# A change to a kernel

A Trainium2 kernel in raw Bass. Each change is traced through the code before it is run; then its result is given, and at the end why.

## The inputs

From the reference program:

~~~python
D_MODEL = 1024
BATCH = 1
SEQ = 512
DEPTH = 2
N_A = DEPTH // 2
N_B = DEPTH - N_A
HEAD_DIM = 64
MIX_WIDTH = D_MODEL
MEM_HEADS = 4
MEM_WIDTH = MEM_HEADS * HEAD_DIM
MEM_LEN = 256
CONV_CH = MIX_WIDTH - MEM_WIDTH
CONV_K = 3
NSA_HEADS = CONV_CH // HEAD_DIM
NSA_KV_GROUPS = 2
NSA_HPG = NSA_HEADS // NSA_KV_GROUPS
N_BRANCH = 3
NSA_Q_WIDTH = NSA_HEADS * HEAD_DIM
NSA_GATE_WIDTH = NSA_HEADS * N_BRANCH
CMP_LEN = 32
CMP_STRIDE = 16
CMP_HIDDEN = 256
SEL_BLOCK = 64
SEL_TOPK = 16
N_LOCAL_SEL = 2
WINDOW = 512
Q_BLOCK = 128
REL_BUCKETS = 32
REL_MAX_DIST = 1024
FF_DIM = 4 * D_MODEL
EPS = 1e-6
NEG = -1e30
FORCE_SCORE = 1e4
N_MIXERS = 2
N_MLA_LAYERS = (DEPTH + 1) // 2
N_DIFF_LAYERS = DEPTH // 2
MLA_NOPE = 128
MLA_ROPE = 64
MLA_V = 128
MLA_HEADS = D_MODEL // MLA_V
MLA_Q_LORA = 384
MLA_KV_LORA = 256
MLA_ROPE_THETA = 10000.0
DIFF_HEAD_DIM = 64
DIFF_HEADS = D_MODEL // (2 * DIFF_HEAD_DIM)
DIFF_ROT_DIM = DIFF_HEAD_DIM // 4
ROPE_THETA = 500000.0
D_FF = 4 * D_MODEL
def setup_inputs(seed=0):
    out = dict(first_inputs(seed))
    for name, value in second_inputs(seed + 1).items():
        if name != "x":
            out[name + "_2"] = value
    return out
def setup_inputs(seed=0):
    import zlib
    import numpy as np
    out = dict(_drawn_inputs(seed))
    spreads = {}
    factors = {'b_q_gain': 7.32,
     'kv_norm': 2.912,
     'k_gain': 7.903,
     'cmp_pos': 3.498,
     'mem_norm': 7.072,
     'mem_q_gain': 8.0,
     'mem_k_gain': 8.0,
     'mla_q_norm_2': 8.0,
     'mla_kv_norm_2': 8.0,
     'diff_lambda_q1_2': 3.583,
     'diff_lambda_q2_2': 8.0,
     'diff_lambda_k2_2': 8.0,
     'diff_subln_2': 21.617}
    for name, (base, spread) in spreads.items():
        noise = np.random.default_rng([zlib.crc32(name.encode()), seed]).standard_normal(out[name].shape)
        drawn = base * np.exp(spread * noise) if base else spread * noise
        out[name] = __import__('jax').numpy.asarray(drawn.astype(out[name].dtype))
    for name, factor in factors.items():
        out[name] = (out[name] * factor).astype(out[name].dtype)
    return out
~~~

## The kernel

This version passes the check below. Parts that the changes do not touch are left out, as marked.

~~~python
from contextlib import ExitStack
import math
import numpy as np
import concourse.bass as bass
from concourse import mybir
F32 = mybir.dt.float32
F32R = mybir.dt.float32r
I32 = mybir.dt.int32
ALU = mybir.AluOpType
ACT = mybir.ActivationFunctionType
P = 128
D = 1024
KT = D // P
S = 512
QT = S // P
MEM = 256
HD = 64
# ... lines 18 to 20 left out
BR = 3
NC_ = 31
# ... lines 23 to 25 left out
CW = 256
YR = 4
# ... lines 28 to 32 left out
RMS_EPS, LN_EPS = 1e-6, 1e-5
# ... lines 34 to 36 left out
DIFF_SCALE = 64 ** -0.5
# ... lines 38 to 42 left out
def columns(rows):
    at, n = {}, 0
    for name, k in rows:
        at[name] = n
# ... lines 47 to 49 left out
COL_B, N_B = columns(ROWS_B)
class At:
    def __init__(self, fixed, i=None, per=0):
        if isinstance(i, int):
            fixed, i, per = fixed + i * per, None, 0
        self.fixed, self.i, self.per = fixed, i, per
    def __add__(self, k):
        return At(self.fixed + k, self.i, self.per)
    def __sub__(self, k):
        return self + -k
    @property
    def v(self):
        return self.fixed if self.i is None else self.i * self.per + self.fixed
    def slot(self, n):
        assert self.per % n == 0
        return self.fixed % n
# ... lines 66 to 81 stand in the diff
    ("norm_a", dict(Q=8, G=1, M=8)), ("a_in", dict(C=10, T=20, Q=2, G=2, M=6)),
    ("out0", dict(C=4, T=8)), ("norm_f0", dict(Q=8, G=1, M=8)), ("mlp0", dict(C=32, T=64, M=32)),
    ("norm_kv", dict(Q=8, G=1, M=8)), ("kv", dict(C=3, T=6, Q=2, G=2)),
    ("cmp", dict(M=4, C=4, T=6, Q=1, G=1)), ("norm_b", dict(Q=8, G=1, M=8)),
    ("b_in", dict(C=5, T=9, Q=8, G=8)), ("bias_c", dict(T=12)), ("out1", dict(C=4, T=8)),
    ("norm_f1", dict(Q=8, G=1, M=8)), ("mlp1", dict(C=32, T=64, M=32)),
    ("split2", dict(M=8)), ("mla_a", dict(C=4, T=6, Q=5, G=2, M=5)),
    ("mla_b", dict(C=5, T=28)), ("rope_mla", dict(T=5)), ("out2", dict(C=4, T=8)),
# ... lines 90 to 95 left out
def bases():
    out, at = {}, dict(C=0, T=0, M=0, Q=0, G=0, L=0)
# ... lines 98 to 104 left out
PIECES = {}
# ... lines 106 to 121 left out
def landed(c):
    done = sum(16 * PIECES.get(k, 1) for k in range(c.fixed % 2, c.fixed + 1, 2))
    return done if c.i is None else c.i * (8 * c.per) + done
def program(nc, a, stop=None):
    ctx = ExitStack()
    with ctx:
        def sem(name):
            return ctx.enter_context(nc.semaphore(name))
        offset = [nc.sbuf_base + (-nc.sbuf_base) % 64]
        def sb(name, shape, dt, at=None):
# ... lines 132 to 137 left out
        X, _ = sb("x", [P, KT, S], F32)
        HH, h_at = sb("operand_hi", [P, KT, S], F32R)
        HL, _ = sb("operand_lo", [P, KT, S], F32R)
        SC, _ = sb("scratch", [P, 16, S], F32, at=h_at)
        FH, f_at = sb("mixed_hi", [P, KT, S], F32R)
        FL, _ = sb("mixed_lo", [P, KT, S], F32R)
        raw, _ = sb("raw_weights", [P, 2, SLOT], F32)
        WH, _ = sb("weights_hi", [P, 2, SLOT], F32R)
        WL, _ = sb("weights_lo", [P, 2, SLOT], F32R)
        arena, _ = sb("arena", [P, 24, S], F32)
        mem_k, _ = sb("mem_k", [P, 2, 2, MEM], F32)
# ... lines 149 to 151 left out
        SF, _ = sb("scratch_mixed", [P, 16, S], F32, at=f_at)
        w2s, _ = sb("compress_w2", [P, 2, 2, HD], F32)
        lam_in, _ = sb("lambda_in", [P, 4, HD], F32)
        sq, _ = sb("square", [P, 2, S], F32)
        rt, _ = sb("rstd", [P, 2, S], F32)
        ident, _ = sb("ident", [P, P], F32)
# ... lines 158 to 162 left out
        eps, _ = sb("eps", [P, 2], F32)
        gates, _ = sb("gates", [P, QT, 36], F32)
        small, _ = sb("small", [P, 160], F32)
        kc, _ = sb("kc", [P, 32], F32)
        vc, _ = sb("vc", [32, 2, HD], F32)
        cst, _ = sb("constant_columns", [P, 8], F32)
        lamt, _ = sb("lambda_columns", [P, 4], F32)
        assert offset[0] <= 229344 - 64, offset[0]
        pg = [ctx.enter_context(nc.psum_tensor(f"product{i}", [P, S], F32)) for i in range(2)]
        ST = [ctx.enter_context(nc.psum_tensor(f"stat{i}", [P, S], F32)) for i in range(2)]
        PS = [ctx.enter_context(nc.psum_tensor(f"scores{i}", [P, S], F32)) for i in range(2)]
        PT = [ctx.enter_context(nc.psum_tensor(f"turned{i}", [P, S], F32)) for i in range(2)]
        PO = ST
        vec_rows = nc.dram_tensor("bias_scratch", [NH, 2048], F32, kind="Internal").ap()
        QMEM0, QMEM1, QN, KS, KW, VSW, BIAS_E = 8, 6, 0, 8, 9, 10, 12
        const_loaded = sem("const_loaded")
# ... lines 179 to 215 left out
        dve_step = Tally(sem("dve_step"))
        stored = sem("stored")
        gainA = lambda name, k: colA[:, COL_A[name] + k:COL_A[name] + k + 1]
        gainB = lambda name, k=0: colB[:, COL_B[name] + k:COL_B[name] + k + 1]
        kpn = lambda w: w.rearrange("(k p) n -> p k n", p=P)
        def load_chunk(sp, c, parts):
# ... lines 222 to 224 left out
            for dst, src in parts:
                sp.dma_start(dst(raw[:, s, :]), src).then_inc(w_loaded[s], 16)
        def full(n, k=KT):
            return lambda r: r[:, 0:k * n].rearrange("p (k n) -> p k n", k=k)
        def split_hi(act, c):
# ... lines 230 to 234 left out
            first = c.fixed - 2 - BASE["cmp"]["C"]
            if first in (0, 2):
                act.wait_ge(half_summed, first // 2 + 1)
            act.activation(WH[:, s, 0:n], raw[:, s, 0:n], ACT.Copy).then_inc(w_hi, 1)
# ... lines 239 to 292 left out
        def square(act, q, src, N=S):
# ... lines 294 to 317 left out
        def low(dve, m, dst, src, hi, also=None):
# ... lines 319 to 351 left out
        def norm_act(act, name, src, dst, N=S, ready=None):
# ... lines 353 to 360 left out
        def norm_dve(dve, name, src, gain, N=S):
# ... lines 362 to 388 left out
        def mlp_act(act, name, i, last=False):
# ... lines 390 to 403 left out
        def mlp_dve(dve, name, i, last=False):
# ... lines 405 to 423 left out
        def turn_pe(pe, name, n, src, rows, N=P):
# ... lines 425 to 434 left out
        def keep(dve, t, dst, src=None, N=S, rows=P):
# ... lines 436 to 464 left out
        def head_norm_dve(dve, t, g, gain, dst, N=S):
# ... lines 466 to 549 left out
        def dve_then(dve, ins):
            then(dve, ins)
# ... lines 552 to 674 left out
        def cmp_dve(dve):
            b = BASE["cmp"]
            split_next(split_lo, dve, At(b["C"]))
            for m in range(4):
# ... lines 679 to 685 left out
                for g in range(2):
                    win = SF[:, 4 + 2 * kv + g, 16 * h:16 * h + 16 * NC_]\
                        .rearrange("p (c t two) -> p t c two", t=8, two=2)[:, :, :, 0]
                    ins = dve.tensor_tensor(flat[:, :, g * NC_:(g + 1) * NC_], win,
# ... lines 690 to 760 left out
        def plain_dve(dve, name, n, dst, N=S, rows=P):
# ... lines 762 to 819 left out
        def trig_dve(dve, W, freq, n):
# ... lines 821 to 830 left out
            for j, quarter in enumerate((0.25, 0.0)):
# ... lines 832 to 836 left out
                for part in parts:
                    dve_then(dve, dve.scalar_tensor_tensor(W[:, j, :], W[:, 4, :], -part, src,
                                                           ALU.mult, ALU.add))
                    src = W[:, j, :]
# ... lines 841 to 848 left out
        def rope_pe(pe, t, src):
            pe.matmul(bank_for(pe, t), perm[:, :], src, start=True, stop=True).then_inc(acc_ready, 1)
        def rope_dve(dve, t, W, src, dst):
            dve.wait_ge(evacuated, (t + 1).v)
            dve_step.add(dve.tensor_tensor(val[:, 0, :], src, W[:, 0, :], ALU.mult))
            dve.tensor_tensor(sq[:, 0, :], ev[:, t.slot(2), :], W[:, 1, :], ALU.mult).then_inc(ev_used, 1)
            dve.wait_ge(dve_step.sem, dve_step.n)
# ... lines 856 to 885 left out
        def mla_a_dve(dve):
# ... lines 887 to 892 left out
            for k in range(5):
# ... lines 894 to 896 left out
                gain = gainB("qn", k) if k < 3 else gainB("kn", k - 3)
                value_free(dve, m)
                dve.scalar_tensor_tensor(vslot(m), arena[:, k, :], gain, rt[:, g % 2, :], ALU.mult,
                                         ALU.mult).then_inc(val_ready, 1)
# ... lines 901 to 903 left out
        V_MLA = arena[:, 16:24, :].rearrange("p (t a) n -> p t (a n)", t=QT)
        def mla_b_pe(pe):
            b = BASE["mla_b"]
            t = At(b["T"])
            for c in range(5):
# ... lines 909 to 912 left out
                if c < 3:
                    for j in range(4):
                        feature_tile(pe, t, slot_view(s, 3, 512), j, (FH, FL), 3).then_inc(acc_ready, 1)
# ... lines 916 to 939 left out
        def mla_b_dve(dve):
            b, n = BASE["mla_b"], 0
            for c in range(5):
                split_next(split_lo, dve, At(b["C"] + c))
                for j in range(MLA_B_TILES[c]):
                    if c < 2:
                        dst = arena[:, 4 * c + j, :]
                    elif c == 2:
                        dst = SC[:, 11 + j, :]
                    elif c == 3:
                        dst = arena[:, 8 + j, :]
                    else:
                        dst = V_MLA[:, j // 2, (j % 2) * S:(j % 2 + 1) * S]
                    keep(dve, At(b["T"] + n), dst)
                    n += 1
        V_DIFF = V_MLA
        D_EXTRA = ["v", 0, 1, "v", 2, 3]
        def diff_pe(pe):
# ... lines 958 to 966 left out
            for c in range(4):
                pe.wait_ge(w_lo, b["C"] + 8 + c + 1)
                w = slot_view((b["C"] + 8 + c) % 2, KT, CW)
                half = 0
# ... lines 971 to 992 left out
        def diff_dve(dve):
            b = BASE["diff"]
            for c in range(12):
# ... lines 996 to 1004 left out
                else:
                    half = 0
                    for j, kind in enumerate(D_EXTRA):
                        t = At(b["T"] + 16 + 6 * (c - 8) + j)
                        if kind == "v":
                            dve.wait_ge(evacuated, (t + 1).v)
                            dve.tensor_copy(V_DIFF[:, 2 * half:2 * half + 2, (c - 8) * CW:(c - 7) * CW],
                                            ev[:, t.slot(2), :].rearrange("p (a n) -> p a n", a=2))\
                                .then_inc(ev_used, 1)
                            half += 1
                        else:
                            n = 4 * (c - 8) + kind
                            rope_dve(dve, t, SF, arena[:, n, :], arena[:, n, :])
# ... lines 1018 to 1217 stand in the diff
            units = []
            for i in range(QT):
                for hh in range(2):
                    units.append(dict(
                        i=i, nk=MEM, vd=HD, cols=hh * HD, first=hh == 0, last=hh == 1, scale=HD ** -0.5,
                        bias=SC[:, 15, 0:MEM],
# ... lines 1224 to 1236 stand in the diff
                        key = [kc[half(g), 0:NC_], arena[half(g), KS, 0:nk], arena[half(g), KW, 0:nk]][br]
                        bias = SC[:, 15, 62 * i + 31 * g:62 * i + 31 * g + 31] if br == 0 else \
                            SC[:, 7 + g, (QT - 1 - i) * P:S]
                        v = (lambda b, it, g=g: vc[0:NC_, g, :]) if br == 0 else \
                            (lambda b, it, g=g, br=br: arena[:, VSW + b // 2, (b % 2) * CW + (br - 1) * P
                                                             + g * HD:(b % 2) * CW + (br - 1) * P + (g + 1) * HD])
# ... lines 1243 to 1262 stand in the diff
                        bias=sq[:, 0, (QT - 1 - i) * P:S],
                        scores=[(SC[:, hh, q], SC[:, 3 + hh, 0:nk]),
# ... lines 1265 to 1292 stand in the diff
               diff_attention()]
        MIXED = {"out0": [0], "out1": [1, 2], "out2": [3], "out3": [4]}
        def mixed_ready(pe, name):
            if name == "out0":
                pe.wait_ge(operand_ready, BASE["out0"]["M"])
            for k in MIXED[name]:
                pe.wait_ge(*att[k]["y"])
        cols_of = lambda w, c0, n=CW: kpn(w)[:, :, c0:c0 + n]
        block = ctx.enter_context(nc.Block())
        @block.sync
        def _(sp):
# ... lines 1304 to 1306 left out
            sp.dma_start(mem_in, a["mem"][0].rearrange("(q p) d -> p q d", p=P)).then_inc(input_loaded, 16)
# ... lines 1308 to 1312 left out
            def stream_mlp(name, up, down):
                up_q = up.rearrange("(k p) n -> p k n", p=P)
                down_q = down.rearrange("(q k p) n -> p q k n", p=P, q=FQ)
                with sp.Fori(0, FQ) as i:
                    for j in range(8):
                        src = up_q[:, :, bass.ds(i * D + j * CW, CW)] if j < 4 else \
# ... lines 1319 to 1372 left out
        def _(pool):
            sent = [0]
            def const(dst, src):
                pool.dma_start(dst, src).then_inc(const_loaded, 16)
# ... lines 1377 to 1388 left out
            def rows(dst, src):
                pool.dma_start(dst, src).then_inc(rows_loaded, 16)
# ... lines 1391 to 1416 left out
            pool.wait_ge(acc_ready, BASE["mem"]["T"])
            hank = bass.AP(vec_rows.tensor, vec_rows.offset, [[1, P], [2048, NH], [1, S]])
            pool.dma_start(arena[:, BIAS_E:BIAS_E + NH, :], hank).then_inc(hankel_loaded, 16)
# ... lines 1420 to 1422 left out
            for hh in range(4):
                src = bass.AP(vec_rows.tensor, vec_rows.offset + hh * 2048 + 1025,
                              [[CSTR, NC_], [4 * 2048, 3], [1, S]])
                pool.dma_start(SC[hh * NC_:(hh + 1) * NC_, 12:15, :], src).then_inc(cmp_rows_loaded, 16)
# ... lines 1427 to 1436 left out
            pool.dma_start(sq[:, 0, :], a["c_mask"]).then_inc(mask_loaded, 16)
            pool.dma_start(perm[:, :], a["c_rope_diff"]).then_inc(perm_loaded, 16)
            att[3]["pool"](pool)
            pool.wait_ge(acc_ready, BASE["diff"]["T"])
            pool.dma_start(SF[:, 2, :].bitcast(I32), pos).then_inc(pos_loaded, 16)
            pool.wait_ge(rotated, 2)
            pool.dma_start(sq[:, 0, :], a["c_mask"]).then_inc(mask_loaded, 16)
            att[4]["pool"](pool)
        @block.tensor
        def _(pe):
            xin = SF[:, 0:8, :].rearrange("p (q a) n -> p q (a n)", q=QT)
            mem_in = SF[:, 8:12, :].rearrange("p (q a) n -> p q (a n)", q=2)
            pe.wait_ge(const_loaded, CONST_DMAS)
# ... lines 1450 to 1512 left out
        def _(act):
            act.wait_ge(eps_set, 1)
            act.wait_ge(const_loaded, CONST_DMAS)
            act.wait_ge(lam_in_ready, 1)
            act.activation(lamt[:, 2:4], lamt[:, 0:2], ACT.Exp).then_inc(lam_exp, 1)
# ... lines 1518 to 1567 left out
        def _(dve):
            dve_step.add(dve.memset(ones[:, :], 1.0))
            dve_step.add(dve.memset(eps[:, 0:1], RMS_EPS))
            dve.memset(eps[:, 1:2], LN_EPS).then_inc(eps_set, 1)
            dve.wait_ge(dve_step.sem, dve_step.n)
            dve.wait_ge(const_loaded, CONST_DMAS)
            dve_then(dve, dve.tensor_tensor_reduce(ev[:, 0, 0:HD], lam_in[:, 0, :], lam_in[:, 1, :], 1.0, 0.0,
                                                   ALU.mult, ALU.add, lamt[:, 0:1]))
            dve.tensor_tensor_reduce(ev[:, 0, HD:P], lam_in[:, 2, :], lam_in[:, 3, :], 1.0, 0.0,
                                     ALU.mult, ALU.add, lamt[:, 1:2]).then_inc(lam_in_ready, 1)
# ... lines 1578 to 1585 left out
            dve_then(dve, dve.tensor_scalar(gainB("sub"), gainB("sub"), 1.0 - LAM0, None, ALU.mult))
# ... lines 1587 to 1595 left out
            dve.memset(SC[:, 15, 0:MEM], 0.0).then_inc(zeros_set, 1)
# ... lines 1597 to 1609 left out
            dve.memset(SC[:, 15, 0:MEM], 0.0).then_inc(zeros_set, 1)
# ... lines 1611 to 1621 left out
            for k in range(5):
                src = SC[:, 11 + k, :] if k < 4 else SF[:, 5, :]
# ... lines 1624 to 1643 left out
CONST_DMAS = 16 * 11
# ... lines 1645 to 1650 left out
def constants():
# ... lines 1652 to 1655 left out
    for hh in range(4):
# ... lines 1657 to 1662 left out
                r[b + j + pairs, b + j] = -1
                r[b + j, b + j + pairs] = 1
        return r
    dist = np.concatenate([511 - np.arange(1024), np.arange(1024) - 512])
    onehot = np.zeros((33, 2048), f)
    onehot[bucket(dist), np.arange(2048)] = dist >= 0
    onehot[32] = dist < 0
    cols = np.zeros((P, 8), f)
# ... lines 1671 to 1676 stand in the diff
                c_rope_latent=rotation(64, 32), c_rope_diff=rotation(64, 8), c_mask=mask)
def kernel(**inputs):
    from concourse import bacc
    from concourse.bass_utils import run_bass_kernel_spmd
    nc = bacc.Bacc("TRN2", target_bir_lowering=False, num_devices=1)
    arrays, tensors = {}, {}
    for name, v in list(inputs.items()) + list(constants().items()):
        v = np.ascontiguousarray(v)
        arrays[f"in_{name}"] = v
        tensors[name] = nc.dram_tensor(f"in_{name}", v.shape, mybir.dt.from_np(v.dtype),
                                       kind="ExternalInput").ap()
# ... lines 1688 to 1691 left out
~~~

## The check

Each version is built for the chip and then run in the instruction-level simulator with its race detector on. The run must end, and the outputs must be finite and agree with the reference within bounds. A version can fail by a data race, a semaphore race, a deadlock, NaN or inf, wrong values, a read of memory that it has not written, or a refusal by the build. The simulator fills memory that was never written with NaN and refuses most reads of bytes that still belong to an earlier tile.

## Change 1, to the kernel above

~~~diff
--- before.py
+++ after.py
@@ -66,16 +66,16 @@
 class Tally:
     def __init__(self, sem):
         self.sem, self.n, self.i, self.per = sem, 0, None, 0
-    def enter(self, i, per):
-        self.i, self.per, self.began = i, per, self.n
-    def leave(self, times):
+    def enter(self, i, per, first=1):
+        self.i, self.per, self.began, self.first = i, per, self.n, first
+    def leave(self, first, end):
         assert self.n - self.began == self.per, (self.n - self.began, self.per)
-        self.n = self.began + self.per * times
+        self.n = self.began + self.per * (end - first)
         self.i = None
     def add(self, ins):
         ins.then_inc(self.sem, 1)
         self.n += 1
-        return At(self.n, self.i, self.per)
+        return At(self.n - self.per * self.first if self.i is not None else self.n, self.i, self.per)
 PHASES = [
     ("turn_col", dict(T=2)), ("turn_x", dict(T=8)), ("turn_mem", dict(T=8)), ("bias_v", dict(T=4)),
     ("norm_mem", dict(Q=8, G=1, M=8)), ("mem", dict(C=4, T=6, Q=4, G=4)), ("bias_e", dict(T=12)),
@@ -1018,200 +1018,255 @@
         def attention(at):
             n, units, times = len(at["units"]), at["units"], at["times"]
             nm = at["name"]
-            staged = sem(nm + "_staged")
+            groups = at["groups"]
+            staged = [sem(f"{nm}_staged_{k}") for k in range(len(groups))]
             scores_ready = sem(nm + "_scores_ready")
             logits_ready = sem(nm + "_logits_ready")
             probs_ready = sem(nm + "_probs_ready")
             turned_ready = sem(nm + "_turned_ready")
             turned_copied = sem(nm + "_turned_copied")
+            weights_ready = sem(nm + "_weights_ready")
             out_ready = sem(nm + "_out_ready")
             out_used = sem(nm + "_out_used")
+            y_summed = sem(nm + "_y_summed")
+            y_rstd = sem(nm + "_y_rstd")
             y_ready = sem(nm + "_y_ready")
             y_turned = sem(nm + "_y_turned")
             y_hi = sem(nm + "_y_hi")
             y_lo = sem(nm + "_y_lo")
-            norm_in = sem(nm + "_norm_in")
-            norm_ln = sem(nm + "_norm_ln")
-            norm_out = sem(nm + "_norm_out")
             ys = [u for u in range(n) if units[u].get("last")]
             ny = len(ys)
-            L = lambda u: SC[:, at["L"] + u % 3, :]
-            Pr = lambda u: SC[:, at["P"] + u % 3, :]
+            normed_out = at.get("norm", False)
+            LP = lambda u: SC[:, at["LP"] + u % 4, :]
             PTs = lambda u: val[:, u % 2, :]
             y = lambda k: rt[:, 0, (k % YR) * P:(k % YR + 1) * P]
-            junk = lambda k: rt[:, 1, (k % 2) * P:(k % 2 + 1) * P]
+            junk = lambda k: rt[:, 1, (k % YR) * P:(k % YR + 1) * P]
             col = lambda kind, u: small[:, kind * n + u:kind * n + u + 1]
+            ycol = lambda kind, k: small[:, 4 * n + kind * ny + k:4 * n + kind * ny + k + 1]
             nk = lambda u: units[u]["nk"]
             kts = lambda u: [(b * P, min(P, nk(u) - b * P)) for b in range((nk(u) + P - 1) // P)]
-            lag = 2 if at.get("norm") else 0
+            lag = 3 if normed_out else 0
             gain = at.get("gain", 1.0)
-            def done(u, i, per=None, cnt=1):
-                return At(u + 1, i, n if per is None else per)
-            def free(u, ring, i, per=None):
-                return At(max(u - ring + 1, 0), i, n if per is None else per)
+            assert n % 4 == 0 and ny % YR == 0 and 4 * n + 2 * ny <= 150
+            def count(u, i, per=n):
+                return At(u + 1, i, per)
+            def wait_free(eng, sem_, u, ring, i, per=n):
+                at_ = At(u + 1 - ring, i, per)
+                if at_.i is not None or at_.fixed > 0:
+                    eng.wait_ge(sem_, at_.v)
+            def wait_staged(eng, reader, u, i):
+                for g, group in enumerate(groups):
+                    if (group["reader"], group["need"]) == (reader, u):
+                        eng.wait_ge(staged[g], count(group["n"] - 1, i, group["n"]).v)
+            def stage(s, d, i, tail):
+                if s - d >= 0:
+                    return None if tail or s - d >= n else (s - d, i)
+                if isinstance(i, int) and i == 0:
+                    return None
+                return (s - d + n, i - 1)
+            def run(eng, steps, enter=None, last=0):
+                steps(0, range(n), False)
+                with eng.Fori(1, times) as i:
+                    if enter:
+                        dve_step.enter(i, enter)
+                    steps(i, range(n), False)
+                    if enter:
+                        dve_step.leave(1, times)
+                steps(times, range(last), True)
+            def y_of(u):
+                return ys.index(u) if u in ys else None
+            DEPTH = 8 + lag
             def pe_part(pe):
-                with pe.Fori(0, times) as i:
-                    for s in range(n + 6 + lag):
-                        if s < n:
-                            u = s
-                            if u == 0:
-                                pe.wait_ge(staged, At(at["copies"], i, at["copies"]).v)
-                            pe.wait_ge(logits_ready, free(u, 2, i).v)
+                def steps(i, ss, tail):
+                    for s in ss:
+                        if (x := stage(s, 0, i, tail)) is not None:
+                            u, it = x
+                            wait_staged(pe, 0, u, it)
+                            wait_free(pe, logits_ready, u, 2, it)
                             parts = units[u]["scores"]
                             for j, (q, k) in enumerate(parts):
                                 ins = pe.matmul(PS[u % 2][:, 0:nk(u)], q, k, start=j == 0,
                                                 stop=j == len(parts) - 1)
                             ins.then_inc(scores_ready, 1)
-                        if 0 <= s - 2 < n:
-                            u = s - 2
-                            pe.wait_ge(probs_ready, done(u, i).v)
-                            pe.wait_ge(turned_copied, free(u, 2, i).v)
+                        if (x := stage(s, 2, i, tail)) is not None:
+                            u, it = x
+                            pe.wait_ge(probs_ready, count(u, it).v)
+                            wait_free(pe, turned_copied, u, 2, it)
                             pe.wait_ge(const_loaded, CONST_DMAS)
                             for at_k, rows in kts(u):
                                 ins = pe.transpose(PT[u % 2][0:rows, at_k:at_k + P],
-                                                   Pr(u)[:, at_k:at_k + rows], ident[:, :])
+                                                   LP(u)[:, at_k:at_k + rows], ident[:, :])
                             ins.then_inc(turned_ready, 1)
-                        if 0 <= s - 3 < n:
-                            u = s - 3
-                            pe.wait_ge(turned_copied, done(u, i).v)
-                            pe.wait_ge(out_used, free(u, 2, i).v)
+                        if (x := stage(s, 4, i, tail)) is not None:
+                            u, it = x
+                            pe.wait_ge(turned_copied, count(u, it).v)
+                            wait_free(pe, out_used, u, 2, it)
                             pe.wait_ge(const_loaded, CONST_DMAS)
                             for b, (at_k, rows) in enumerate(kts(u)):
                                 ins = pe.matmul(PO[u % 2][:, 0:units[u]["vd"]],
-                                                PTs(u)[0:rows, at_k:at_k + P], units[u]["v"](b, i),
+                                                PTs(u)[0:rows, at_k:at_k + P], units[u]["v"](b, it),
                                                 start=b == 0, stop=b == len(kts(u)) - 1)
                             ins.then_inc(out_ready, 1)
-                        if s - 5 - lag in ys:
-                            k = ys.index(s - 5 - lag)
-                            pe.wait_ge(y_ready, done(k, i, ny).v)
-                            pe.wait_ge(y_lo, free(k, 2, i, ny).v)
+                        if (x := stage(s, 6 + lag, i, tail)) is not None and y_of(x[0]) is not None:
+                            k, it = y_of(x[0]), x[1]
+                            pe.wait_ge(y_ready, count(k, it, ny).v)
+                            wait_free(pe, y_lo, k, 2, it, ny)
                             pe.transpose(pg[k % 2][:, 0:P], y(k), ident[:, :]).then_inc(y_turned, 1)
+                run(pe, steps, last=DEPTH)
             def act_part(act):
-                with act.Fori(0, times) as i:
-                    for s in range(n + 6 + lag):
-                        if s < n:
-                            u = s
-                            act.wait_ge(logits_ready, done(u, i).v)
-                            act.wait_ge(turned_ready, free(u, 3, i).v)
-                            act.activation(Pr(u)[:, 0:nk(u)], L(u)[:, 0:nk(u)], ACT.Exp, scale=-1.0,
-                                           bias=col(0, u), accum_out=col(1, u)).then_inc(probs_ready, 1)
-                        if 0 <= s - 2 < n:
-                            u = s - 2
+                def steps(i, ss, tail):
+                    for s in ss:
+                        if (x := stage(s, 2, i, tail)) is not None:
+                            u, it = x
                             rows = min(P, nk(u))
-                            act.wait_ge(turned_ready, done(u, i).v)
-                            act.wait_ge(out_ready, free(u, 2, i).v)
+                            act.wait_ge(turned_ready, count(u, it).v)
+                            wait_free(act, out_ready, u, 2, it)
                             act.activation(PTs(u)[0:rows, 0:len(kts(u)) * P],
                                            PT[u % 2][0:rows, 0:len(kts(u)) * P],
                                            ACT.Copy).then_inc(turned_copied, 1)
-                        if at.get("norm") and s - 5 in ys:
-                            k = ys.index(s - 5)
-                            c = units[ys[k]]["i"]
-                            act.wait_ge(norm_in, done(k, i, ny).v)
-                            act.activation(col(3, k), col(3, n - 1 - k), ACT.Ln, scale=1.0 / P,
-                                           bias=eps[:, 0:1]).then_inc(norm_ln, 1)
-                            act.wait_ge(norm_ln, done(k, i, ny).v)
-                            act.activation(col(4, k), col(3, k), ACT.Exp, scale=-0.5).then_inc(norm_out, 1)
-                        if s - 5 - lag in ys:
-                            k = ys.index(s - 5 - lag)
+                        if (x := stage(s, 0, i, tail)) is not None:
+                            u, it = x
+                            act.wait_ge(logits_ready, count(u, it).v)
+                            act.activation(LP(u)[:, 0:nk(u)], LP(u)[:, 0:nk(u)], ACT.Exp, scale=-1.0,
+                                           bias=col(0, u), accum_out=col(1, u)).then_inc(probs_ready, 1)
+                        if (x := stage(s, 6 + lag, i, tail)) is not None and y_of(x[0]) is not None:
+                            k, it = y_of(x[0]), x[1]
                             c = units[ys[k]]["i"] * P
-                            act.wait_ge(y_turned, done(k, i, ny).v)
-                            act.activation(FH[:, at["tile"](k, i), c:c + P], pg[k % 2][:, 0:P], ACT.Copy,
+                            act.wait_ge(y_turned, count(k, it, ny).v)
+                            act.activation(FH[:, at["tile"](k, it), c:c + P], pg[k % 2][:, 0:P], ACT.Copy,
                                            scale=gain).then_inc(y_hi, 1)
+                run(act, steps, last=DEPTH)
             def dve_part(dve):
-                with dve.Fori(0, times) as i:
-                    dve_step.enter(i, at["steps"])
-                    for s in range(n + 7 + lag):
-                        if s < n:
-                            u = s
-                            if u == 0:
-                                dve.wait_ge(staged, At(at["copies"], i, at["copies"]).v)
-                            dve.wait_ge(scores_ready, done(u, i).v)
-                            dve.wait_ge(probs_ready, free(u, 3, i).v)
+                names = dict(col=col, ycol=ycol, count=count, wait_free=wait_free, out_ready=out_ready,
+                             out_used=out_used, weights_ready=weights_ready, y_turned=y_turned, y_ready=y_ready,
+                             y_summed=y_summed, probs_ready=probs_ready, ny=ny, junk=junk, n=n,
+                             wait_staged=wait_staged)
+                def steps(i, ss, tail):
+                    for s in ss:
+                        if (x := stage(s, 0, i, tail)) is not None:
+                            u, it = x
+                            wait_staged(dve, 1, u, it)
+                            dve.wait_ge(scores_ready, count(u, it).v)
+                            wait_free(dve, turned_ready, u, 4, it)
                             dve.memset(small[:, 150 + u % 6:151 + u % 6], 0.0)
-                            dve.tensor_tensor_reduce(L(u)[:, 0:nk(u)], PS[u % 2][:, 0:nk(u)],
+                            dve.tensor_tensor_reduce(LP(u)[:, 0:nk(u)], PS[u % 2][:, 0:nk(u)],
                                                      units[u]["bias"], -units[u]["scale"], 3.0e38,
                                                      ALU.add, ALU.min, col(0, u)).then_inc(logits_ready, 1)
-                        if at.get("norm") and s - 6 in ys:
-                            k = ys.index(s - 6)
-                            dve.wait_ge(norm_out, done(k, i, ny).v)
-                            dve.tensor_scalar(y(k), y(k), col(4, k), None, ALU.mult).then_inc(y_ready, 1)
-                        if 0 <= s - 3 < n:
-                            u = s - 3
+                        if normed_out and (x := stage(s, 8, i, tail)) is not None and y_of(x[0]) is not None:
+                            k, it = y_of(x[0]), x[1]
+                            dve.wait_ge(y_rstd, count(k, it, ny).v)
+                            dve.tensor_scalar(y(k), y(k), ycol(1, k), None, ALU.mult).then_inc(y_ready, 1)
+                        if (x := stage(s, 5, i, tail)) is not None:
+                            u, it = x
                             k = min(j for j in range(ny) if ys[j] >= u)
-                            at["finish"](dve, u, i, k, y(k), PO[u % 2][:, 0:units[u]["vd"]], dict(
-                                col=col, done=done, free=free, out_ready=out_ready, out_used=out_used,
-                                y_turned=y_turned, y_ready=y_ready, norm_in=norm_in, ny=ny, junk=junk, n=n))
-                        if s - 6 - lag in ys:
-                            k = ys.index(s - 6 - lag)
+                            at["finish"](dve, u, it, k, y(k), PO[u % 2][:, 0:units[u]["vd"]], names)
+                        if (x := stage(s, 2, i, tail)) is not None:
+                            u, it = x
+                            at["weight"](dve, u, it, names)
+                        if (x := stage(s, 7 + lag, i, tail)) is not None and y_of(x[0]) is not None:
+                            k, it = y_of(x[0]), x[1]
                             c = units[ys[k]]["i"] * P
-                            tile = at["tile"](k, i)
-                            dve.wait_ge(y_hi, done(k, i, ny).v)
+                            tile = at["tile"](k, it)
+                            dve.wait_ge(y_hi, count(k, it, ny).v)
                             dve.scalar_tensor_tensor(FL[:, tile, c:c + P], pg[k % 2][:, 0:P], gain,
                                                      FH[:, tile, c:c + P].bitcast(F32), ALU.mult,
                                                      ALU.subtract).then_inc(y_lo, 1)
-                    dve_step.leave(times)
+                run(dve, steps, enter=at["steps"], last=DEPTH)
             def pool_part(pool):
-                with pool.Fori(0, times) as i:
-                    pool.wait_ge(scores_ready, At(0, i, n).v)
-                    pool.wait_ge(logits_ready, At(0, i, n).v)
-                    pool.wait_ge(out_used, At(0, i, n).v)
-                    pool.wait_ge(const_loaded, CONST_DMAS)
-                    for dst, src in at["stage"](i):
-                        pool.tensor_copy(dst, src).then_inc(staged, 1)
+                def steps(i, ss, tail):
+                    if tail:
+                        return
+                    for g, group in enumerate(groups):
+                        freed = (scores_ready, logits_ready, weights_ready)[group["reader"]]
+                        wait_free(pool, freed, group["last"] - n, 0, i)
+                        pool.wait_ge(const_loaded, CONST_DMAS)
+                        for dst, src in group["copies"](i):
+                            pool.tensor_copy(dst, src).then_inc(staged[g], 1)
+                if not normed_out:
+                    run(pool, steps)
+                    return
+                def both(i, ss, tail):
+                    steps(i, ss, tail)
+                    for s in ss:
+                        if (x := stage(s, 6, i, tail)) is not None and y_of(x[0]) is not None:
+                            k, it = y_of(x[0]), x[1]
+                            pool.wait_ge(y_summed, count(k, it, ny).v)
+                            pool.tensor_tensor(ycol(1, k), ycol(0, k), cst[:, 3:4], ALU.pow)\
+                                .then_inc(y_rstd, 1)
+                run(pool, both, last=DEPTH)
             return dict(pe=pe_part, act=act_part, dve=dve_part, pool=pool_part,
                         y=(y_lo, times * ny))
-        def weight_of_row(dve, u, i, k, y, s):
-            col = s["col"]
-            dve.wait_ge(s["out_ready"], s["done"](u, i).v)
-            dve_then(dve, dve.reciprocal(col(2, u), col(1, u)))
+        def weight_plain(dve, u, i, s):
+            dve.wait_ge(s["probs_ready"], s["count"](u, i).v)
+            dve.reciprocal(s["col"](2, u), s["col"](1, u)).then_inc(s["weights_ready"], 1)
         def finish_plain(units):
             def finish(dve, u, i, k, y, O, s):
                 unit = units[u]
-                weight_of_row(dve, u, i, k, y, s)
+                dve.wait_ge(s["out_ready"], s["count"](u, i).v)
+                dve.wait_ge(s["weights_ready"], s["count"](u, i).v)
                 if unit["first"]:
-                    dve.wait_ge(s["y_turned"], s["free"](k, YR, i, s["ny"]).v)
+                    s["wait_free"](dve, s["y_turned"], k, YR, i, s["ny"])
                 c = unit["cols"]
                 ins = dve.tensor_scalar(y[:, c:c + unit["vd"]], O, s["col"](2, u), None, ALU.mult)
                 ins.then_inc(s["out_used"], 1)
                 if unit.get("last"):
                     dve.engine_nop().then_inc(s["y_ready"], 1)
             return finish
+        def weight_sparse(units):
+            def weight(dve, u, i, s):
+                unit, col = units[u], s["col"]
+                s["wait_staged"](dve, 2, u, i)
+                dve.wait_ge(s["probs_ready"], s["count"](u, i).v)
+                g = SC[:, 15, 248 + 6 * unit["i"] + unit["gate"]:249 + 6 * unit["i"] + unit["gate"]]
+                rows = cst[:, 2:3] if unit["br"] == 0 and unit["i"] == 0 else 1.0
+                dve_then(dve, dve.reciprocal(col(2, u), col(1, u)))
+                dve.tensor_scalar(col(3, u), col(2, u), g, rows, ALU.mult, ALU.mult)\
+                    .then_inc(s["weights_ready"], 1)
+            return weight
         def finish_sparse(units):
             def finish(dve, u, i, k, y, O, s):
                 unit, col = units[u], s["col"]
-                weight_of_row(dve, u, i, k, y, s)
-                g = SC[:, 15, 248 + 6 * unit["i"] + unit["gate"]:249 + 6 * unit["i"] + unit["gate"]]
-                rows = cst[:, 2:3] if unit["br"] == 0 and unit["i"] == 0 else 1.0
-                dve_then(dve, dve.tensor_scalar(col(3, u), col(2, u), g, rows, ALU.mult, ALU.mult))
+                dve.wait_ge(s["out_ready"], s["count"](u, i).v)
+                dve.wait_ge(s["weights_ready"], s["count"](u, i).v)
                 if unit["first"]:
-                    dve.wait_ge(s["y_turned"], s["free"](k, YR, i, s["ny"]).v)
+                    s["wait_free"](dve, s["y_turned"], k, YR, i, s["ny"])
                 c = unit["cols"]
                 if unit["br"] == 0:
                     ins = dve.tensor_scalar(y[:, c:c + HD], O, col(3, u), None, ALU.mult)
                 else:
-                    dve.wait_ge(s["out_used"], s["done"](u - 1, i).v)
+                    dve.wait_ge(s["out_used"], s["count"](u - 1, i).v)
                     ins = dve.scalar_tensor_tensor(y[:, c:c + HD], O, col(3, u), y[:, c:c + HD],
                                                    ALU.mult, ALU.add)
                 ins.then_inc(s["out_used"], 1)
                 if unit.get("last"):
                     dve.engine_nop().then_inc(s["y_ready"], 1)
             return finish
+        def weight_diff(units):
+            def weight(dve, u, i, s):
+                col = s["col"]
+                dve.wait_ge(s["probs_ready"], s["count"](u, i).v)
+                if units[u]["first"]:
+                    dve.reciprocal(col(2, u), col(1, u)).then_inc(s["weights_ready"], 1)
+                else:
+                    dve_then(dve, dve.reciprocal(col(3, u), col(1, u)))
+                    dve.tensor_scalar(col(2, u), col(3, u), lamt[:, 1:2], None, ALU.mult)\
+                        .then_inc(s["weights_ready"], 1)
+            return weight
         def finish_diff(units):
             def finish(dve, u, i, k, y, O, s):
                 unit, col = units[u], s["col"]
-                weight_of_row(dve, u, i, k, y, s)
+                dve.wait_ge(s["out_ready"], s["count"](u, i).v)
+                dve.wait_ge(s["weights_ready"], s["count"](u, i).v)
                 if unit["first"]:
-                    dve.wait_ge(s["y_turned"], s["free"](k, YR, i, s["ny"]).v)
+                    s["wait_free"](dve, s["y_turned"], k, YR, i, s["ny"])
                     dve.tensor_scalar(y, O, col(2, u), None, ALU.mult).then_inc(s["out_used"], 1)
                 else:
-                    dve_then(dve, dve.tensor_scalar(col(2, u), col(2, u), lamt[:, 1:2], None, ALU.mult))
-                    dve.wait_ge(s["out_used"], s["done"](u - 1, i).v)
+                    dve.wait_ge(s["out_used"], s["count"](u - 1, i).v)
                     dve.scalar_tensor_tensor(y, O, col(2, u), y, ALU.mult, ALU.add)\
                         .then_inc(s["out_used"], 1)
-                    dve.wait_ge(s["out_used"], s["done"](u, i).v)
-                    dve.wait_ge(const_loaded, CONST_DMAS)
-                    dve.tensor_tensor_reduce(s["junk"](k), y, y, 1.0, 0.0, ALU.mult, ALU.add,
-                                             col(3, s["n"] - 1 - k)).then_inc(s["norm_in"], 1)
+                    dve.wait_ge(s["out_used"], s["count"](u, i).v)
+                    dve.tensor_tensor_reduce(s["junk"](k), y, y, 1.0 / P, RMS_EPS, ALU.mult, ALU.add,
+                                             s["ycol"](0, k)).then_inc(s["y_summed"], 1)
             return finish
         half = lambda hh: slice(hh * HD, (hh + 1) * HD)
         def mem_attention(l, slot):
@@ -1224,13 +1279,14 @@
                         scores=[(SC[half(hh), 0, i * P:(i + 1) * P], SC[half(hh), 3, 0:MEM])],
                         v=lambda b, it, hh=hh: mem_v[:, l, b, bass.ds(it * P + hh * HD, HD)]))
             return attention(dict(
-                name=f"mem{l}", units=units, times=2, L=5, P=8, copies=2, steps=len(units),
-                tile=lambda k, it: bass.ds(it + 6, 1), finish=finish_plain(units),
-                stage=lambda it: [(SC[:, 0, :], arena[:, bass.ds(it + slot, 1), :]),
-                                  (SC[:, 3, 0:MEM], mem_k[:, l, bass.ds(it, 1), :])]))
+                name=f"mem{l}", units=units, times=2, LP=5, steps=0,
+                tile=lambda k, it: bass.ds(it + 6, 1), finish=finish_plain(units), weight=weight_plain,
+                groups=[dict(reader=0, need=0, last=7, n=2, copies=lambda it: [
+                    (SC[:, 0, :], arena[:, bass.ds(it + slot, 1), :]),
+                    (SC[:, 3, 0:MEM], mem_k[:, l, bass.ds(it, 1), :])])]))
         def sparse_attention():
             units = []
-            for i in range(QT):
+            for i in reversed(range(QT)):
                 for g in range(2):
                     for br in range(BR):
                         nk = NC_ if br == 0 else (i + 1) * P
@@ -1243,20 +1299,33 @@
                         units.append(dict(i=i, br=br, nk=nk, vd=HD, cols=g * HD, gate=3 * g + br,
                                           first=(g, br) == (0, 0), last=(g, br) == (1, 2), scale=1.0,
                                           bias=bias, scores=[(SC[half(g), 0, i * P:(i + 1) * P], key)], v=v))
+            compressed = lambda g: SC[:, 15, 0:248].rearrange("p (i g c) -> p i g c", i=QT, g=2)[:, :, g, :]
             return attention(dict(
-                name="sparse", units=units, times=6, L=1, P=4, copies=7, steps=2 * len(units),
+                name="sparse", units=units, times=6, LP=1, steps=len(units),
                 tile=lambda k, it: bass.ds(it, 1), finish=finish_sparse(units),
-                stage=lambda it: [(SC[:, 0, :], arena[:, bass.ds(it + QN, 1), :])] +
-                                 [(SC[:, 7 + g, :], arena[:, bass.ds(it + BIAS_E + 6 * g, 1), :])
-                                  for g in range(2)] +
-                                 [(SC[:, 15, 0:248].rearrange("p (i g c) -> p i g c", i=QT, g=2)[:, :, g, :],
-                                   CMPB[:, :, bass.ds(it * NC_ + 6 * g * NC_, NC_)]) for g in range(2)] +
-                                 [(SC[:, 15, 248:272].rearrange("p (i g c) -> p i g c", i=QT, g=2)[:, :, g, :],
-                                   gates[:, :, bass.ds(it * BR + 18 * g, BR)]) for g in range(2)]))
+                weight=weight_sparse(units),
+                groups=[
+                    dict(reader=0, need=0, last=17, n=1, copies=lambda it: [
+                        (SC[:, 0, P:S], arena[:, bass.ds(it + QN, 1), P:S])]),
+                    dict(reader=1, need=0, last=17, n=4, copies=lambda it: [
+                        (compressed(g)[:, 1:QT], CMPB[:, 1:QT, bass.ds(it * NC_ + 6 * g * NC_, NC_)])
+                        for g in range(2)] + [
+                        (SC[:, 7 + g, 0:S - P], arena[:, bass.ds(it + BIAS_E + 6 * g, 1), 0:S - P])
+                        for g in range(2)]),
+                    dict(reader=0, need=18, last=23, n=1, copies=lambda it: [
+                        (SC[:, 0, 0:P], arena[:, bass.ds(it + QN, 1), 0:P])]),
+                    dict(reader=1, need=0, last=23, n=4, copies=lambda it: [
+                        (compressed(g)[:, 0:1], CMPB[:, 0:1, bass.ds(it * NC_ + 6 * g * NC_, NC_)])
+                        for g in range(2)] + [
+                        (SC[:, 7 + g, S - P:S], arena[:, bass.ds(it + BIAS_E + 6 * g, 1), S - P:S])
+                        for g in range(2)]),
+                    dict(reader=2, need=0, last=23, n=2, copies=lambda it: [
+                        (SC[:, 15, 248:272].rearrange("p (i g c) -> p i g c", i=QT, g=2)[:, :, g, :],
+                         gates[:, :, bass.ds(it * BR + 18 * g, BR)]) for g in range(2)])]))
         def mla_attention():
             units = []
-            for i in range(QT):
-                for hh in range(2):
+            for hh in range(2):
+                for i in range(QT):
                     nk, q = (i + 1) * P, slice(i * P, (i + 1) * P)
                     units.append(dict(
                         i=i, nk=nk, vd=P, cols=0, first=True, last=True, hh=hh, scale=MLA_SCALE,
@@ -1265,28 +1334,31 @@
                                 (SC[half(hh), 2, q], SC[half(hh), 15, 0:nk])],
                         v=lambda b, it, hh=hh: V_MLA[:, b, bass.ds(it * 2 * P + hh * P, P)]))
             return attention(dict(
-                name="latent", units=units, times=4, L=5, P=8, copies=5, steps=len(units),
-                tile=lambda k, it: bass.ds(it * 2 + k % 2, 1), finish=finish_plain(units),
-                stage=lambda it: [(SC[:, hh, :], arena[:, bass.ds(it * 2 + hh, 1), :]) for hh in range(2)] +
-                                 [(SC[:, 2, :], SC[:, bass.ds(it + 11, 1), :])] +
-                                 [(SC[:, 3 + hh, :], arena[:, bass.ds(it * 2 + 8 + hh, 1), :])
-                                  for hh in range(2)]))
+                name="latent", units=units, times=4, LP=5, steps=0,
+                tile=lambda k, it: bass.ds(it * 2 + k // QT, 1), finish=finish_plain(units),
+                weight=weight_plain,
+                groups=[dict(reader=0, need=4 * hh, last=4 * hh + 3, n=3, copies=lambda it, hh=hh: [
+                    (SC[:, hh, :], arena[:, bass.ds(it * 2 + hh, 1), :]),
+                    (SC[half(hh), 2, :], SC[half(hh), bass.ds(it + 11, 1), :]),
+                    (SC[:, 3 + hh, :], arena[:, bass.ds(it * 2 + 8 + hh, 1), :])]) for hh in range(2)]))
         def diff_attention():
             units = []
-            for i in range(QT):
-                for m in range(2):
-                    nk = (i + 1) * P
-                    units.append(dict(
-                        i=i, nk=nk, vd=P, cols=0, first=m == 0, last=m == 1, scale=DIFF_SCALE,
-                        bias=sq[:, 0, (QT - 1 - i) * P:S],
-                        scores=[(SC[half(m), 0, i * P:(i + 1) * P], SC[half(m), 3, 0:nk])],
-                        v=lambda b, it: V_DIFF[:, b, bass.ds(it * P, P)]))
+            for hh in range(2):
+                for i in range(QT):
+                    for m in range(2):
+                        nk = (i + 1) * P
+                        units.append(dict(
+                            i=i, nk=nk, vd=P, cols=0, first=m == 0, last=m == 1, scale=DIFF_SCALE,
+                            bias=sq[:, 0, (QT - 1 - i) * P:S],
+                            scores=[(SC[half(m), hh, i * P:(i + 1) * P], SC[half(m), 3 + hh, 0:nk])],
+                            v=lambda b, it, hh=hh: V_DIFF[:, b, bass.ds(it * 2 * P + hh * P, P)]))
             return attention(dict(
-                name="diff", units=units, times=8, L=5, P=8, copies=2, steps=len(units) * 3 // 2,
-                tile=lambda k, it: bass.ds(it, 1), finish=finish_diff(units), norm=True,
-                gain=gainB("sub"),
-                stage=lambda it: [(SC[:, 0, :], arena[:, bass.ds(it, 1), :]),
-                                  (SC[:, 3, :], arena[:, bass.ds(it + 8, 1), :])]))
+                name="diff", units=units, times=4, LP=5, steps=len(units) // 2,
+                tile=lambda k, it: bass.ds(it * 2 + k // QT, 1), finish=finish_diff(units), norm=True,
+                weight=weight_diff(units), gain=gainB("sub"),
+                groups=[dict(reader=0, need=8 * hh, last=8 * hh + 7, n=2, copies=lambda it, hh=hh: [
+                    (SC[:, hh, :], arena[:, bass.ds(it * 2 + hh, 1), :]),
+                    (SC[:, 3 + hh, :], arena[:, bass.ds(it * 2 + 8 + hh, 1), :])]) for hh in range(2)]))
         CMPB = SC[:, 9:12, :].rearrange("p a n -> p (a n)")[:, 0:QT * NH * NC_]\
             .rearrange("p (i c) -> p i c", i=QT)
         att = [mem_attention(0, QMEM0), sparse_attention(), mem_attention(1, QMEM1), mla_attention(),
@@ -1671,6 +1743,7 @@
     cols[:, 0] = (10000.0 ** (-2.0 * (p % 32) / 64)).astype(f)
     cols[:, 1] = np.where(p % 64 < 16, 500000.0 ** (-2.0 * (p % 8) / 16), 0).astype(f)
     cols[:, 2] = p >= 31
+    cols[:, 3] = -0.5
     mask = np.where(384 + p[:, None] - np.arange(S)[None, :] >= 0, 0, NEG).astype(f)
     return dict(c_ident=np.eye(P, dtype=f), c_halves=(p[:, None] // HD == p[None, :] // HD).astype(f),
                 c_cols=cols, c_onehot=onehot, c_neg=np.full((1, NH), NEG, f), c_flip=flip, c_keys=keys,
~~~

### Trace

**Step 1. Hunks.**
- `Tally`: `enter` takes `first`; `leave(first, end)`; `add` subtracts `per * first` inside a loop. Touches `dve_step`.
- `attention`: one `staged` semaphore per group; new `weights_ready`, `y_summed`, `y_rstd`; `norm_*` removed. `L` and `Pr` merge into an in-place ring `LP` of 4. New `ycol`, `wait_free`, `wait_staged`, `stage`, `run` (trip 0 peeled, `Fori(1, times)`, tail). Stage offsets change. Pool gains `ALU.pow`.
- `weight_*` functions are split from `finish_*`.
- mem: `LP=5`, one group.
- sparse: `i` reversed, `LP=1`, five groups.
- mla and diff: `hh` outermost, two groups; diff has n=16, `times=4`.
- constants: `cols[:, 3] = -0.5`.

**Step 2. `stage` and counts.** For `s-d<0` the call returns `(s-d+n, i-1)`. The largest offset is `7+lag`: 7 with n=8, 10 with n=16, so the index is never negative. The tail covers `range(8+lag)` and so every offset. `wait_free` at loop index 1 with `it=i-1=0` only meets late units (u ≥ n-d). For mem, PE stage 6 reaches u≥2, k≥1: `y_lo` value 1+1-2=0. DVE stage 5 reaches u≥3, with first units 4 and 6: `y_turned` values 2+1-4=-1 and 0.

**Step 3. The -1.** For mem, n=8 and `ys=[1,3,5,7]`, ny=4. DVE at loop i=1, s=1 runs finish for u=4, it=i-1, k=2: `At(2+1-4, it, 4)`. If `at_.i` is symbolic there, the wait is emitted with value `(i-1)*4-1`, which is -1 at i=1. For mla (ny=8, all units first), stage 5 at s=0 gives u=3, k=3, value 0. For sparse, u≥19 holds no first unit (firsts 0, 6, 12, 18). For diff, u≥11 gives k≥6, positive. So the two mem attentions issue `dve.wait_ge(y_turned, reg)` with a register value of -1 if `at_.i` is symbolic there. A signed compare passes at once. An unsigned compare waits for ever. The Trainium skill does not say which applies. The remaining late-unit waits: stage 2 has u≥6 with ring 2, stage 4 has u≥4 with ring 2; both are positive. PE stage 6 for mla has u≥2, value ≥1.

**Step 4. `dve_step`.** For sparse there is one `dve_then` per weight. The peeled trip runs stage 2 for u=0..21, adding 22. The loop adds 24 per trip, which matches `steps=24`. At i=1, `began+j-24+24` is right. `leave` adds 24·5 and the tail adds 2. For diff a loop trip has 8 non-first units, matching `16//2`. mem and mla use `steps=0` and add nothing. `then` is left out of the listing.

**Step 5. LP ring.** DVE writes `LP(u)` after `turned_ready ≥ u-3`, so the transposes of u-4 are finished; these waited on `probs_ready`, which covers ACT's in-place write. ACT waits on `logits_ready`, PE on `probs_ready`. `n % 4 == 0` keeps the slots aligned across trips. Slots are SC 5..8 (1..4 for sparse), clear of 0..4 and 15 (of 0, 7, 8 and 9..11 for sparse). Closed.

**Step 6. Columns.** `col(0,u)` is rewritten at u+n after `turned_ready ≥ u+n-3`, which covers exp(u). `col(1,u)` is rewritten by exp(u+n) and read by weight(u) at DVE step u+2. ACT waits on `logits(u+n)`, which waited on `scores_ready(u+n)`. PE issued scores(u+n) after PV(u+3), which waited `out_used` of finish(u+1). finish(u+1) waited `weights_ready ≥ u+2`. Closed for n=8. `col(2,u)` is read by finish(u) and rewritten by weight(u+n) after `probs(u+n)`; the same PE chain passes `out_used(u+1)`, and the count includes u. Closed. The assertion gives 104 for sparse and 80 for diff, both ≤150.

**Step 7. Deadlock by steps.** PE step s needs logits(s-2), probs(s-2), copied(s-4) and out_used(s-6), the last from DVE step s-1. DVE step s needs scores(s), turned(s-4), out_ready(s-5) from PE step s-1, and probs(s-2). ACT step s needs turned(s-2) from PE step s and out_ready(s-4) from PE step s, then logits(s) from DVE step s. PE's PV(s-4) needs copied(s-4) from ACT step s-2. `y_ready` for u comes at DVE step u+5 (u+8 for diff) and PE needs it at u+6 (u+9). `y_lo(k-2)` for mla comes at DVE step u+5 and PE needs it at u+6. `y_turned(k-4)` comes at PE step u+2 and DVE needs it at u+5. No cycle.

**Step 8. Pool staging.** `wait_free(pool, freed, last-n, 0, i)` gives `last-n+1+i*n`, the count through `last` of trip i-1; trip 0 skips it.
- Sparse, trip i+1: group 4 needs weight(23,i), run at DVE step 1 of trip i+1. DVE step 0 needs groups 1 and 3, which precede it on Pool. weight(0,i+1) at step 2 waits for group 4. No cycle.
- Bias columns: unit `i=3` reads `0:S`, hence group 3 has `need=0`. Units 18..23 read only `384:512` and block `i=0`, so group 1 may free at 17. Closed.
- Diff: Pool trip i+1 stages group 0 (scores through 7 of trip i), then group 1 (scores through 15 of trip i), and only then runs the pow for units 10..15 of trip i and 0..9 of trip i+1.

**Step 9. Diff on Pool.** In trip 0 the pows for u=1..9 (s=7..15) follow both groups. PE step 8 needs group 1, already staged. In trip 1, group 1 needs scores(15,0). PE step 15 comes after y transposes for u≤5, whose pows belong to trip 0. The pow for u=11 is needed at DVE step 19, after scores(15). PE step 16 needs group 0 of trip 1, issued after the pow of u=9, whose `y_summed` comes at DVE step 14. In trip 1, group 0 for trip 2 follows the pow of (9,1) likewise. No cycle.

**Step 10. mla staging.** The two groups copy opposite partition halves of `SC[:,2]`; each is read only by its own `hh` units. The source is `SC[half, it+11]` and the destination has the same partitions. Closed.

**Step 11. `ycol` and `junk`.** `ycol(0,k)` is rewritten one trip later. Its finish follows the `y_turned` wait for k+4, which follows `y_ready` and `y_rstd`, so the earlier pow is finished. `ycol(1,k)` is rewritten after that `y_summed`. `junk(k)` is reused at k+4 behind `y_turned(k)`. Value: sum/128 seeded with eps, to the power -0.5, equals the old Ln and Exp.

**Step 12. New operand.** `pool.tensor_tensor(..., ALU.pow)` has only SBUF fp32 operands. `cst[:,3]` is read after Pool's `const_loaded` wait. The Trainium skill does not say whether GpSimd accepts `pow`.

**Step 13. PSUM.** PT, PO and pg each have ring-2 waits between writer and reader. `pg[k%2]` is read by ACT and then by DVE behind `y_hi`. Closed. The dummy memset is unchanged.

**Step 14. Forecast.** No race was found. One possible defect is in the printed arithmetic: DVE in mem0 waits on `y_turned` with a register value of -1 at loop index 1 if `at_.i` is symbolic there. Read as unsigned, DVE stalls there and every engine stalls behind it. The passing code clamped such values with `max(..., 0)`, and `wait_free` drops the clamp for symbolic trips. A refusal of `pow` on Pool would come earlier but rests on no printed rule. The expected failure is a hang.

Verdict before the run: it deadlocks (chance of passing: 42 in 100).

### Result

The version failed with a data race.

~~~text
RaceCondition: Serialization hazard (Pool instruction with Q7 core 4 reading SBUF partitions 64-79 then Pool instruction with Q7 core 0 reading SBUF partitions 64-79): the earlier instruction is Pool instruction #134 and engine Pool is only synchronized with Pool instructions through #126 when the current instruction issues; two Q7 cores both reading, or both writing, the same 16 SBUF partitions at the same time can corrupt data and hang the Pool engine (seen on trn2 hardware). Make the Pool engine wait for the earlier instruction's completion before it issues the current one.
Earlier instruction:
I-773 :  PL TensorCopy wait:S[const_loaded]>=176 out=[dt.float32@scratch_52_set+512:[[8192, 128], [1, 512]]] in=[dt.float32@arena_58_set+512:[[12288, 128], [1, 512]]]  update:S[latent_staged_1]++1
Current instruction:
I-774 :  PL TensorCopy out=[dt.float32@scratch_52_set+525312:[[8192, 64], [1, 512]]] in=[dt.float32@scratch_52_set+529920:[[8192, 64], [1, 512]]]  update:S[latent_staged_1]++1
~~~

## Trying a fix

Earlier instruction #134, I-773, is group 1's full copy `(SC[:, hh, :], arena[...])`: 128 partitions from partition 0, so core 4 reads 64-79. The current I-774 is `(SC[half(hh), 2, :], SC[half(hh), bass.ds(it + 11, 1), :])` at hh=1: 64 partitions from partition 64, so core 0 reads 64-79. I-774 has no wait, and Pool is synchronized only through #126. The change split the formerly full copy into halves; the `SC[:, 3 + hh, :]` copy after I-774 repeats the clash. A repair can keep matching core assignments or wait around I-774. Full copies supply the former, but group 0 may not overwrite hh=1's rows early, so each group needs its own slot: 2 and 9. Ring `LP` is 5..8; the old `P=8` ring used 8..10. Other printed staging copies and pow operands start at partition 0.

~~~diff
--- before.py
+++ after.py
@@ -1332,5 +1332,5 @@
                         bias=sq[:, 0, (QT - 1 - i) * P:S],
                         scores=[(SC[:, hh, q], SC[:, 3 + hh, 0:nk]),
-                                (SC[half(hh), 2, q], SC[half(hh), 15, 0:nk])],
+                                (SC[half(hh), 2 + 7 * hh, q], SC[half(hh), 15, 0:nk])],
                         v=lambda b, it, hh=hh: V_MLA[:, b, bass.ds(it * 2 * P + hh * P, P)]))
             return attention(dict(
@@ -1340,5 +1340,5 @@
                 groups=[dict(reader=0, need=4 * hh, last=4 * hh + 3, n=3, copies=lambda it, hh=hh: [
                     (SC[:, hh, :], arena[:, bass.ds(it * 2 + hh, 1), :]),
-                    (SC[half(hh), 2, :], SC[half(hh), bass.ds(it + 11, 1), :]),
+                    (SC[:, 2 + 7 * hh, :], SC[:, bass.ds(it + 11, 1), :]),
                     (SC[:, 3 + hh, :], arena[:, bass.ds(it * 2 + 8 + hh, 1), :])]) for hh in range(2)]))
         def diff_attention():
~~~

Every latent staging copy now starts at partition 0, so one Q7 core serves the same rows throughout. Slot 2 is read only by hh=0 and slot 9 only by hh=1, behind unchanged counts of three copies. The new risk is an earlier reader of slot 9 unfinished when Pool first writes it; the left-out waits that protect slots 0 to 4 and order slots 11 to 14 likely cover it. Diff attention may still hide another fault. Chance of passing: 82 in 100.

The patched version passed the check.

The run confirms that the latent staging copies now pass the detector and that it reports nothing further; the patched version was not run on a chip. The patch cures the fault: all six copies give each row to one Q7 core. It gives up the half-width copies and takes slot 9 as well. Waits on `staged[g]` before and after the half copy would also do. That left-out waits protect slot 9 on entry remains a guess about unprinted lines.

## Why change 1 failed

The deciding rule comes from the message: two Q7 cores must not both read, or both write, the same 16 partitions unsynchronized. The Trainium skill, "GPSIMD Engine Reference", agrees that consecutive Pool instructions are no barrier between cores. Before the change, the whole copy of `SC[:, 2, :]` kept the cores aligned.

On trn2 such a meeting has been seen to corrupt data and hang the engine, as the message says; whether the cores meet depends on timing, and the failing version was not run on a chip.

The trace in hindsight. Step 10 went wrong: "The source is `SC[half, it+11]` and the destination has the same partitions. Closed." It compared bytes only and never looked at the copy's neighbours on Pool. The printed code showed `half(1)` between two 128-partition copies, with no wait in the `group["copies"](i)` loop. Step 14's "No race was found" is therefore false.

The -1 of step 3 is counted correctly as the fixed part (u=4, k=2, `2+1-4`), but the wait and the hang drawn from it were a guess. The patched version keeps the same `wait_free` code and does not hang in the simulator; on a chip this is not run. It also keeps the `ALU.pow` left open in step 12, so the build accepts it.

To carry over. The Q7 cores are counted from an operand's start partition. When a change gives an operand of a Pool compute instruction another start partition, or puts such an instruction beside ones that start elsewhere, check each earlier Pool instruction that may be unfinished, and each later one. Where two of them let different cores both read, or both write, the same 16 partitions, Pool must wait for the earlier one's completion before it issues the later one. Disjoint bytes do not close that check.
